# Transformer block with gated convolution, windowed attention and routed expert feed-forward

A Trainium2 kernel in Tile, and a series of changes to it. Each change is traced through the code, then its result is given.

`Dense` walks four chunks of 512 tokens through convolution, attention, projection and routing, and leaves residual rows, normalised rows and expert slot lists in DRAM. `Moe` then visits 32 experts; each has one base block of 128 token slots and, under run-time conditions, extra blocks. A weight chunk is loaded by a `sync` DMA into an `r` tile, and ScalarE and VectorE split it into the high and low halves of a `w` tile that TensorE multiplies. GpSimd gathers token rows and adds the results back into `d.h`, and a last loop normalises the output. Dependencies between instructions are tracked automatically, and a tile's slot is returned only after every accessor of that tile.

## The inputs

The reference program's inputs, by name, type and shape:

~~~text
x: float32 [1, 2048, 1024]
g_mix: float32 [1, 1024]
w_in: float32 [1, 1024, 3840]
w_dw: float32 [1, 31, 1, 512]
b_dw: float32 [1, 512]
ln_conv_g: float32 [1, 512]
ln_conv_b: float32 [1, 512]
sinks: float32 [1, 8]
w_conv_out: float32 [1, 512, 1024]
w_attn_out: float32 [1, 512, 1024]
w_out: float32 [1, 1024, 1024]
g_ffn: float32 [1, 1024]
w_group: float32 [1, 1024, 4]
b_group: float32 [1, 4]
w_expert: float32 [1, 1024, 32]
b_expert: float32 [1, 32]
w_gate: float32 [1, 32, 1024, 512]
w_up: float32 [1, 32, 1024, 512]
w_down: float32 [1, 32, 512, 1024]
g_final: float32 [1024]
~~~

## The kernel

This version passes the check below.

~~~python
from contextlib import ExitStack
import concourse.bass as bass
import concourse.tile as tile
from concourse import mybir
from concourse._compat import with_exitstack
from concourse.masks import make_identity
F32 = mybir.dt.float32
F32R = mybir.dt.float32r
BF16 = mybir.dt.bfloat16
I32 = mybir.dt.int32
AF = mybir.ActivationFunctionType
OP = mybir.AluOpType
AX = mybir.AxisListType
ENG = mybir.EngineType
PSUM = bass.MemoryType.PSUM
T, D = 2048, 1024
CC, CW = 512, 31
NH, HD, WIN = 8, 64, 128
NG, EG, NE = 4, 8, 32
FF = 512
EPS = 1e-6
TC = 512
NCH = T // TC
NT = TC // 128
RAW, WBUF, AHEAD = 8, 17, 4
FIXED = 2
NBMAX = T // 128
KD = D // 128
BIG = 1.0e30
def _f(ap):
    return ap.bitcast(F32)
def rsqrt(nc, pool, x, shape, scale, tag):
    V = nc.vector
    v = pool.tile(shape, F32, name=tag + "v")
    V.tensor_scalar(v, x, scale, EPS, op0=OP.mult, op1=OP.add)
    r = pool.tile(shape, F32, name=tag + "r")
    nc.scalar.activation(r, v, AF.Sqrt)
    V.reciprocal(r, r)
    V.tensor_tensor(v, v, r, OP.mult)
    V.tensor_tensor(v, v, r, OP.mult)
    V.tensor_scalar(v, v, -0.5, 1.5, op0=OP.mult, op1=OP.add)
    V.tensor_tensor(r, r, v, OP.mult)
    return r
class Dense:
    def __init__(self, tc, ctx, con, a, d):
        self.tc, self.nc, self.con, self.a, self.d = tc, tc.nc, con, a, d
        ec = ctx.enter_context
        self.xn = ec(tc.tile_pool(name="xn", bufs=1))
        self.gm = ec(tc.tile_pool(name="gm", bufs=24))
        self.raw = ec(tc.tile_pool(name="draw", bufs=3))
        self.whi = ec(tc.tile_pool(name="dwhi", bufs=3))
        self.wlo = ec(tc.tile_pool(name="dwlo", bufs=3))
        self.wk = ec(tc.tile_pool(name="dwk", bufs=1))
        self.sm = ec(tc.tile_pool(name="dsm", bufs=2))
        self.ps = ec(tc.tile_pool(name="dps", bufs=1, space=PSUM))
        wk = self.wk
        self.hist = wk.tile([128, 4, CW - 1], F32, name="hist")
        self.nc.vector.memset(self.hist, 0.0)
        self.khi, self.klo, self.vhi, self.vlo = [
            wk.tile([128, 128 + TC], F32R, name=n) for n in ("khi", "klo", "vhi", "vlo")]
        self.xhi, self.xlo = [self.xn.tile([128, KD, TC], F32R, name=n) for n in ("xhi", "xlo")]
        self.qhi, self.qlo = [wk.tile([128, 4, TC], F32R, name=n) for n in ("qhi", "qlo")]
    def unit(self, dt=F32):
        return self.gm.tile([128, CW - 1 + TC], dt, name="gm")
    def scratch(self):
        return self.wk.tile([128, TC], F32, name="sg", bufs=3)
    def mm(self):
        return self.ps.tile([128, 512], F32, name="mm", bufs=4)
    def tp(self):
        return self.ps.tile([128, 512], F32, name="tp", bufs=2)
    def split(self, hi, lo, src):
        self.nc.scalar.copy(hi, src)
        self.nc.vector.tensor_sub(lo, src, _f(hi))
    def weights(self, parts):
        raw = self.raw.tile([128, 1024], F32, name="raw")
        for dst, src in parts:
            self.nc.sync.dma_start(dst(raw), src)
        hi = self.whi.tile([128, 1024], F32R, name="whi")
        lo = self.wlo.tile([128, 1024], F32R, name="wlo")
        self.split(hi, lo, raw)
        return hi, lo
    def wcols(self, w, c0):
        src = w.rearrange("(k p) c -> p k c", p=128)[:, :, c0:c0 + 128]
        return self.weights([(lambda r: r.rearrange("p (k c) -> p k c", c=128), src)])
    def prod3(self, out, ws, xs):
        n = len(ws)
        for k in range(n):
            (wh, wl), (xh, xl) = ws[k], xs[k]
            for i, (w, x) in enumerate(((wh, xh), (wh, xl), (wl, xh))):
                self.nc.tensor.matmul(out, w, x, start=k == 0 and i == 0, stop=k == n - 1 and i == 2)
    def rstd(self, ss, n, cnt):
        return rsqrt(self.nc, self.sm, ss, [128, n], 1.0 / cnt, "rs")
    def norm_in(self, c):
        nc, con = self.nc, self.con
        for i in range(NT):
            x = self.wk.tile([128, D], F32, name="x", bufs=2)
            nc.sync.dma_start(x, self.a.x[c * TC + i * 128:c * TC + (i + 1) * 128, :])
            sq = self.scratch().bitcast(BF16)
            ss = self.sm.tile([128, 1], F32, name="ss")
            nc.scalar.activation(sq, x, AF.Square, accum_out=ss)
            rs = self.rstd(ss, 1, D)
            nc.vector.scalar_tensor_tensor(x, x, rs, con.gmix, op0=OP.mult, op1=OP.mult)
            for s in range(2):
                p = self.tp()
                for k in range(4):
                    nc.tensor.transpose(p[:, k * 128:(k + 1) * 128], x[:, (4 * s + k) * 128:(4 * s + k + 1) * 128],
                                        con.ident)
                dst = (slice(None), slice(4 * s, 4 * s + 4), slice(i * 128, (i + 1) * 128))
                self.split(self.xhi[dst], self.xlo[dst], p.rearrange("p (k t) -> p k t", t=128))
        self.xT = [(self.xhi[:, k, :], self.xlo[:, k, :]) for k in range(KD)]
    def proj(self, c0=None, w=None):
        if w is None:
            w = self.wcols(self.a.w_in, c0)
        hi, lo = w
        p = self.mm()
        self.prod3(p, [(hi[:, k * 128:(k + 1) * 128], lo[:, k * 128:(k + 1) * 128]) for k in range(KD)], self.xT)
        return p
    def conv_in(self, c, t):
        nc = self.nc
        pg = self.proj(CC + t * 128)
        sg = self.scratch()
        nc.scalar.activation(sg, pg, AF.Sigmoid)
        self.behind(self.CONV_STEP)
        pa = self.proj(t * 128)
        v = self.unit()
        nc.gpsimd.tensor_copy(v[:, 0:CW - 1], self.hist[:, t, :])
        nc.vector.tensor_mul(v[:, CW - 1:], pa, sg)
        nc.gpsimd.tensor_copy(self.hist[:, t, :], v[:, TC:])
        self.behind(self.CONV_STEP)
        if t == 0:
            self.acc = []
        self.bg.append(self.conv(t, v))
    CONV_STEP = 5
    def behind(self, n):
        while n and self.bg:
            try:
                next(self.bg[0])
                n -= 1
            except StopIteration:
                self.bg.pop(0)
    def qkv(self, c):
        nc, con = self.nc, self.con
        win = self.a.w_in.rearrange("(k p) c -> p k c", p=128)
        q0 = 2 * CC
        if c:
            for t in (self.khi, self.klo, self.vhi, self.vlo):
                nc.scalar.copy(t[:, 0:128], _f(t[:, TC:]))
        p = self.proj(q0 + 512)
        self.split(self.khi[:, 128:], self.klo[:, 128:], p)
        self.behind(self.CONV_STEP)
        p = self.proj(q0 + 640)
        vc = self.scratch()
        nc.scalar.copy(vc, p)
        pv = self.tp()
        for i in range(NT):
            nc.tensor.transpose(pv[:, i * 128:(i + 1) * 128], vc[:, i * 128:(i + 1) * 128], con.ident)
        self.split(self.vhi[:, 128:], self.vlo[:, 128:], pv)
        self.behind(self.CONV_STEP)
        for j in range(4):
            parts = []
            for s in range(2):
                cs = q0 + (j + 4 * s) * HD
                parts.append((lambda r, s=s: r.rearrange("p (k c) -> p k c", c=128)[:, :, s * HD:(s + 1) * HD],
                              win[:, :, cs:cs + HD]))
            p = self.proj(w=self.weights(parts))
            nc.scalar.activation(self.qhi[:, j, :], p, AF.Copy, scale=HD ** -0.5)
            nc.vector.scalar_tensor_tensor(self.qlo[:, j, :], p, HD ** -0.5, _f(self.qhi[:, j, :]),
                                           op0=OP.mult, op1=OP.subtract)
            self.behind(self.CONV_STEP)
    def conv(self, t, v):
        nc, con = self.nc, self.con
        a = self.unit()[:, :TC]
        self.acc.append(a)
        nc.vector.tensor_scalar(a, v[:, 0:TC], con.cw[:, t, 0:1], con.cw[:, t, CW:CW + 1], op0=OP.mult, op1=OP.add)
        yield
        for j in range(1, CW):
            nc.vector.scalar_tensor_tensor(a, v[:, j:j + TC], con.cw[:, t, j:j + 1], a, op0=OP.mult, op1=OP.add)
            yield
    def conv_norm(self, c):
        nc, con = self.nc, self.con
        pm = self.mm()
        for t in range(4):
            nc.tensor.matmul(pm, con.mean, self.acc[t], start=t == 0, stop=t == 3)
        for t in range(4):
            nc.vector.tensor_sub(self.acc[t], self.acc[t], pm)
        pv = self.mm()
        for t in range(4):
            sq = self.scratch()
            nc.scalar.activation(sq, self.acc[t], AF.Square)
            nc.tensor.matmul(pv, con.mean, sq, start=t == 0, stop=t == 3)
        rs, t2 = self.scratch(), self.scratch()
        nc.scalar.activation(rs, pv, AF.Sqrt, bias=con.eps)
        nc.vector.reciprocal(rs, rs)
        nc.scalar.activation(t2, rs, AF.Square)
        nc.vector.scalar_tensor_tensor(t2, pv, EPS, t2, op0=OP.add, op1=OP.mult)
        nc.vector.tensor_scalar(t2, t2, -0.5, 1.5, op0=OP.mult, op1=OP.add)
        nc.vector.tensor_mul(rs, rs, t2)
        self.y = []
        for t in range(4):
            a = self.acc[t]
            nc.vector.tensor_mul(a, a, rs)
            nc.scalar.activation(a, a, AF.Silu, bias=con.cw[:, t, CW + 2:CW + 3], scale=con.cw[:, t, CW + 1:CW + 2])
            hi, lo = self.unit(F32R)[:, :TC], self.unit(F32R)[:, :TC]
            self.split(hi, lo, a)
            self.y.append((hi, lo))
    def gate(self, j):
        g = []
        for s in range(2):
            p = self.proj(2 * CC + 768 + s * D + j * 128)
            t = self.unit()[:, :TC]
            self.nc.scalar.activation(t, p, AF.Sigmoid)
            g.append(t)
            self.behind(self.CONV_STEP)
        self.gates.append(g)
    def attend(self, c, n, kv):
        nc, con, wk, sm = self.nc, self.con, self.wk, self.sm
        first = c == 0 and n == 0
        k0 = 128 if first else 0
        ps_ = slice(64 * kv, 64 * kv + 64)
        qs = slice(n * 128, n * 128 + 128)
        ks = slice(n * 128 + k0, n * 128 + 256)
        S = wk.tile([128, 4, 256], F32, name="h", bufs=NT)
        sink = con.sinks[:, kv * 4:kv * 4 + 4]
        m = sm.tile([128, 4], F32, name="m")
        for pair in range(2):
            p = self.ps.tile([128, 2, 256], F32, name="sc", bufs=2)
            for hh in range(2):
                j = pair * 2 + hh
                ops = ((self.qhi, self.khi), (self.qhi, self.klo), (self.qlo, self.khi))
                for i, (q, k) in enumerate(ops):
                    nc.tensor.matmul(p[:, hh, k0:], q[ps_, j, qs], k[ps_, ks], start=i == 0, stop=i == 2)
            for hh in range(2):
                j = pair * 2 + hh
                nc.vector.tensor_tensor_reduce(S[:, j, k0:], p[:, hh, k0:], con.bias[:, kv * 4 + j, k0:], 1.0,
                                               sink[:, j:j + 1], OP.add, OP.max, m[:, j:j + 1])
        nm = sm.tile([128, 4], F32, name="nm")
        nc.vector.tensor_scalar(nm, m, -1.0, None, op0=OP.mult)
        den = sm.tile([128, 4], F32, name="den")
        for j in range(4):
            nc.scalar.activation(S[:, j, k0:], S[:, j, k0:], AF.Exp, bias=nm[:, j:j + 1], accum_out=den[:, j:j + 1])
        es = sm.tile([128, 4], F32, name="es")
        nc.vector.tensor_tensor(es, sink, nm, OP.add)
        nc.scalar.activation(es, es, AF.Exp)
        nc.vector.tensor_tensor(den, den, es, OP.add)
        rd = sm.tile([128, 4], F32, name="rd")
        nc.vector.reciprocal(rd, den)
        for j in range(4):
            nc.vector.tensor_scalar(S[:, j, k0:], S[:, j, k0:], rd[:, j:j + 1], None, op0=OP.mult)
        PT = {}
        for kb in range(1 if first else 0, 2):
            p = self.tp()
            for j in range(4):
                nc.tensor.transpose(p[:, j * 128:(j + 1) * 128], S[:, j, kb * 128:(kb + 1) * 128], con.ident)
            hi = wk.tile([128, 512], F32R, name="phi", bufs=2)
            lo = wk.tile([128, 512], F32R, name="plo", bufs=2)
            self.split(hi, lo, p)
            PT[kb] = (hi, lo)
        o = self.mm()
        kbs = sorted(PT)
        self.prod3(o, [(self.vhi[:, (n + kb) * 128:(n + kb + 1) * 128], self.vlo[:, (n + kb) * 128:(n + kb + 1) * 128])
                       for kb in kbs], [PT[kb] for kb in kbs])
        src = o[ps_, :].rearrange("p (j q) -> p j q", q=128)
        self.split(self.qhi[ps_, :, qs], self.qlo[ps_, :, qs], src)
    def merge_attn(self, c):
        nc = self.nc
        wao = self.a.w_attn_out.rearrange("(s j p) c -> s p j c", s=2, p=HD)
        for j in range(0, KD, 2):
            cs = slice(j * 128, (j + 2) * 128)
            r3 = lambda r: r.rearrange("p (k c) -> p k c", c=256)
            hi, lo = self.weights([(lambda r: r3(r)[0:64], wao[0, :, :, cs]), (lambda r: r3(r)[64:128], wao[1, :, :, cs])])
            for s in range(2):
                p = self.mm()
                self.prod3(p, self.wtiles(hi, lo, s), [(self.qhi[:, k, :], self.qlo[:, k, :]) for k in range(4)])
                ga = self.gates[j + s][1]
                nc.vector.tensor_mul(ga, ga, p)
    @staticmethod
    def wtiles(hi, lo, s):
        return [(hi[:, k * 256 + s * 128:k * 256 + (s + 1) * 128], lo[:, k * 256 + s * 128:k * 256 + (s + 1) * 128])
                for k in range(4)]
    def merge_conv(self, c):
        nc = self.nc
        wco = self.a.w_conv_out.rearrange("(k p) c -> p k c", p=128)
        self.mg = []
        for j in range(0, KD, 2):
            cs = slice(j * 128, (j + 2) * 128)
            hi, lo = self.weights([(lambda r: r.rearrange("p (k c) -> p k c", c=256), wco[:, :, cs])])
            for s in range(2):
                p = self.mm()
                self.prod3(p, self.wtiles(hi, lo, s), self.y)
                gc, ga = self.gates[j + s]
                nc.vector.tensor_mul(p, gc, p)
                nc.vector.tensor_add(p, ga, p)
                mh, ml = self.unit(F32R)[:, :TC], self.unit(F32R)[:, :TC]
                self.split(mh, ml, p)
                self.mg.append((mh, ml))
    def out_proj(self, c):
        nc, con, wk = self.nc, self.con, self.wk
        hs = []
        for i in range(NT):
            h = wk.tile([128, D], F32, name="h", bufs=NT)
            nc.sync.dma_start(h, self.a.x[c * TC + i * 128:c * TC + (i + 1) * 128, :])
            hs.append(h)
        wo = self.a.w_out.rearrange("(k p) c -> p k c", p=128)
        for q in range(4):
            cs = slice(q * 256, (q + 1) * 256)
            ws = []
            for s in range(2):
                hi, lo = self.weights([(lambda r: r.rearrange("p (k c) -> p k c", c=256), wo[:, 4 * s:4 * s + 4, cs])])
                ws += [(hi[:, k * 256:(k + 1) * 256], lo[:, k * 256:(k + 1) * 256]) for k in range(4)]
            for i in range(NT):
                p = self.mm()
                ts = slice(i * 128, (i + 1) * 128)
                self.prod3(p[:, :256], [(mh[:, ts], ml[:, ts]) for mh, ml in self.mg], ws)
                nc.vector.tensor_add(hs[i][:, cs], hs[i][:, cs], p[:, :256])
        ss = self.sm.tile([128, NT], F32, name="ss")
        for i in range(NT):
            rows = slice(c * TC + i * 128, c * TC + (i + 1) * 128)
            nc.sync.dma_start(self.d.h[rows, :], hs[i])
            sq = self.scratch().bitcast(BF16)
            nc.scalar.activation(sq, hs[i], AF.Square, accum_out=ss[:, i:i + 1])
        rs = self.rstd(ss, NT, D)
        for i in range(NT):
            rows = slice(c * TC + i * 128, c * TC + (i + 1) * 128)
            nc.vector.scalar_tensor_tensor(hs[i], hs[i], rs[:, i:i + 1], con.gffn, op0=OP.mult, op1=OP.mult)
            nc.sync.dma_start(self.d.xn2[rows, :], hs[i])
        self.hs = hs
    def router(self, c):
        nc, con, wk, sm = self.nc, self.con, self.wk, self.sm
        pl = self.mm()
        for k in range(KD):
            p = self.tp()
            for i in range(NT):
                nc.tensor.transpose(p[:, i * 128:(i + 1) * 128], self.hs[i][:, k * 128:(k + 1) * 128], con.ident)
            hi = wk.tile([128, 512], F32R, name="phi", bufs=2)
            lo = wk.tile([128, 512], F32R, name="plo", bufs=2)
            self.split(hi, lo, p)
            nc.tensor.matmul(pl, con.wr[:, k, :], hi, start=k == 0, stop=False)
            nc.tensor.matmul(pl, con.wr[:, k, :], lo, start=False, stop=k == KD - 1)
        lt = self.scratch()
        nc.scalar.copy(lt, pl)
        pt = self.tp()
        for i in range(NT):
            nc.tensor.matmul(pt[:, i * 36:(i + 1) * 36], lt[:, i * 128:(i + 1) * 128], con.sel, start=True, stop=True)
        L = sm.tile([128, NT, 36], F32, name="L", bufs=1)
        ptv = pt[:, 0:NT * 36].rearrange("p (i e) -> p i e", e=36)
        nc.vector.tensor_tensor(L, ptv, con.br.unsqueeze(1).to_broadcast([128, NT, 36]), OP.add)
        self.route(c, L)
    def route(self, c, L):
        nc, con, sm = self.nc, self.con, self.sm
        V = nc.vector
        def t(name, *s, dt=F32):
            return sm.tile([128, NT] + list(s), dt, name=name, bufs=1)
        def bc(ap, n):
            return ap.unsqueeze(2).to_broadcast([128, NT, n])
        def io(ap, n):
            return ap[:, 0:n].unsqueeze(1).to_broadcast([128, NT, n])
        def argmax(x, n, tag):
            mx = t(tag + "m")
            V.tensor_reduce(mx, x, AX.X, OP.max)
            eq = t(tag + "q", n)
            V.tensor_tensor(eq, x, bc(mx, n), OP.is_equal)
            V.tensor_tensor(eq, eq, io(con.iom, n), OP.mult)
            ix = t(tag + "i")
            V.tensor_reduce(ix, eq, AX.X, OP.min)
            oh = t(tag + "o", n)
            V.tensor_tensor(oh, io(con.iom, n), bc(ix, n), OP.is_equal)
            return mx, ix, oh
        gl = L[:, :, 0:NG]
        gmx, gix, goh = argmax(gl, NG, "g")
        gs = t("gs", NG)
        V.tensor_tensor(gs, gl, bc(gmx, NG), OP.subtract)
        nc.scalar.activation(gs, gs, AF.Exp)
        pg = t("pg")
        V.tensor_reduce(pg, gs, AX.X, OP.add)
        V.reciprocal(pg, pg)
        em = t("em", NG, EG)
        el = L[:, :, NG:].rearrange("p i (g e) -> p i g e", e=EG)
        for i in range(NT):
            V.tensor_tensor(em[:, i], el[:, i], goh[:, i, :].unsqueeze(2).to_broadcast([128, NG, EG]), OP.mult)
        ei = t("ei", EG)
        V.tensor_reduce(ei, em.rearrange("p i g e -> p i e g"), AX.X, OP.add)
        m1, i1, o1 = argmax(ei, EG, "a")
        e2 = t("e2", EG)
        V.scalar_tensor_tensor(e2, o1, -BIG, ei, op0=OP.mult, op1=OP.add)
        m2, i2, _ = argmax(e2, EG, "b")
        ex = t("ex")
        V.tensor_tensor(ex, m2, m1, OP.subtract)
        nc.scalar.activation(ex, ex, AF.Exp)
        r = t("r")
        V.tensor_scalar(r, ex, 1.0, None, op0=OP.add)
        V.reciprocal(r, r)
        V.tensor_tensor(r, r, pg, OP.mult)
        ent = t("ent", 2, 2, dt=I32)
        w = _f(ent)
        V.tensor_copy(w[:, :, 0, 1], r)
        V.tensor_tensor(w[:, :, 1, 1], r, ex, OP.mult)
        nc.gpsimd.iota(ent[:, :, :, 0], pattern=[[128, NT], [0, 2]], base=c * TC, channel_multiplier=1)
        eid = t("eid", 2)
        gb = t("gb")
        V.tensor_scalar(gb, gix, float(EG), float(32 * EG + 32), op0=OP.mult, op1=OP.add)
        V.tensor_tensor(eid[:, :, 0], gb, i1, OP.add)
        V.tensor_tensor(eid[:, :, 1], gb, i2, OP.add)
        oh = t("oh", 2, NE)
        for k in range(2):
            V.tensor_tensor(oh[:, :, k, :], con.io32k.unsqueeze(1).to_broadcast([128, NT, NE]), bc(eid[:, :, k], NE),
                            OP.is_equal)
        A = t("A", NE, dt=BF16)
        V.tensor_tensor(A, oh[:, :, 0, :], oh[:, :, 1, :], OP.add)
        pp = self.tp()
        for i in range(NT):
            o = pp[:, i * NE:(i + 1) * NE]
            nc.tensor.matmul(o, con.tri, A[:, i, :], start=True, stop=i == 0)
            for i2_ in range(i):
                nc.tensor.matmul(o, con.one, A[:, i2_, :], start=False, stop=i2_ == i - 1)
        o = pp[:, NT * NE:(NT + 1) * NE]
        for i in range(NT):
            nc.tensor.matmul(o, con.one, A[:, i, :], start=i == 0, stop=i == NT - 1)
        pos = t("pos", NE)
        V.tensor_tensor(pos, pp[:, 0:NT * NE].rearrange("p (i e) -> p i e", e=NE),
                        con.run.unsqueeze(1).to_broadcast([128, NT, NE]), OP.add)
        V.tensor_tensor(con.run, con.run, o, OP.add)
        for k in range(2):
            V.tensor_tensor(oh[:, :, k, :], oh[:, :, k, :], pos, OP.mult)
        sp = t("sp", 2)
        V.tensor_reduce(sp, oh, AX.X, OP.add)
        si = t("si", 2, dt=I32)
        V.tensor_copy(si, sp)
        V.tensor_scalar(si, si, 7, None, op0=OP.arith_shift_right)
        sh = t("sh", 2)
        V.tensor_copy(sh, si)
        rw = t("rw", 2)
        V.tensor_scalar(rw, eid, float(NBMAX), None, op0=OP.mult)
        V.scalar_tensor_tensor(rw, sp, float(NE * NBMAX), rw, op0=OP.mult, op1=OP.add)
        V.scalar_tensor_tensor(rw, sh, float(1 - 128 * NE * NBMAX), rw, op0=OP.mult, op1=OP.add)
        ri = t("ri", 2, dt=I32)
        V.tensor_copy(ri, rw)
        for i in range(NT):
            for k in range(2):
                st = nc.gpsimd.indirect_dma_start(
                    out=self.d.slots, out_offset=bass.IndirectOffsetOnAxis(ap=ri[:, i, k:k + 1], axis=0),
                    in_=ent[:, i, k, :], in_offset=None)
                for o in self.d.scat:
                    self.tc.declare_no_dep(st.ins, o.ins, reason="rows of another assignment")
                self.d.scat.append(st)
    def run(self):
        self.bg = []
        self.norm_in(0)
        for c in range(NCH):
            self.gates = []
            for t in range(0 if c == 0 else 2, 4):
                self.conv_in(c, t)
            self.qkv(c)
            for i in range(8):
                self.gate(i)
                if i == 6:
                    self.behind(1000)
                    self.conv_norm(c)
                self.attend(c, i // 2, i % 2)
            self.merge_attn(c)
            self.merge_conv(c)
            if c + 1 < NCH:
                self.norm_in(c + 1)
            self.out_proj(c)
            if c + 1 < NCH:
                for t in range(2):
                    self.conv_in(c + 1, t)
            self.router(c)
class Moe:
    def __init__(self, tc, ctx, con, a, d):
        self.tc, self.nc, self.con, self.a, self.d = tc, tc.nc, con, a, d
        self.order = dict((i, i) for i in range(FIXED))
        ec = ctx.enter_context
        self.raw = ec(tc.tile_pool(name="raw", bufs=RAW, reuse_waits="tile"))
        self.w = ec(tc.tile_pool(name="w", bufs=WBUF, reuse_waits="tile"))
        wk = self.wk = ec(tc.tile_pool(name="mwk", bufs=1, reuse_waits="tile"))
        self.ps = ec(tc.tile_pool(name="mps", bufs=1, space=PSUM))
        self.W, self.sl, self.code = {}, {}, {}
    def setup(self):
        wk = self.wk
        self.h = wk.tile([128, FF], F32, name="h")
        self.pidx = wk.tile([128, 1], I32, name="pidx")
        self.xb = wk.tile([128, D], F32, name="xb")
        self.xe = wk.tile([128, D], F32, name="xe")
        for t in (self.xb, self.xe):
            self.nc.gpsimd.memset(t, 0.0)
    def split(self, hi, lo, src):
        self.nc.scalar.copy(hi, src)
        self.nc.vector.tensor_sub(lo, src, _f(hi))
    def of(self, ap, i):
        e = self.order[i]
        return ap[e] if isinstance(e, int) else ap[bass.ds(e, 1)].rearrange("o r c -> (o r) c")
    def fetch(self, i, cs):
        out = []
        for c in cs if i < NE else ():
            r = self.raw.tile([128, 1024], F32, name="r")
            if c < KD:
                src = self.of((self.a.w_gate, self.a.w_up)[c % 2], i).rearrange("(k p) c -> p k c", p=128)
                self.nc.sync.dma_start(r.rearrange("p (k c) -> p k c", c=FF), src[:, c // 2 * 2:c // 2 * 2 + 2, :])
            else:
                src = self.of(self.a.w_down, i)
                self.nc.sync.dma_start(r, src[(c - KD) * 128:(c - KD + 1) * 128, :])
            w = self.w.tile([128, 2, 1024], F32R, name="w")
            self.W.setdefault(i, {})[c] = (w[:, 0, :], w[:, 1, :])
            out.append((w, r))
        return out
    def halve(self, ws):
        for w, r in ws:
            self.split(w[:, 0, :], w[:, 1, :], r)
    def load(self, i, cs):
        self.halve(self.fetch(i, cs))
    def load_slots(self, i):
        if i >= NE:
            return
        t = self.wk.tile([128, NBMAX, 2], I32, name="sl", bufs=4)
        sv = self.d.slots.rearrange("(p c) w -> p c w", p=128)
        self.code[i] = v = self.nc.values_load(self.row[0:1, i:i + 1], min_val=0, max_val=NE * NBMAX + NE - 1)
        if i not in self.order:
            self.order[i] = v % NE
        e = self.order[i]
        self.nc.sync.dma_start(t, sv[:, e * NBMAX:(e + 1) * NBMAX, :] if isinstance(e, int)
                               else sv[:, bass.ds(e * NBMAX, NBMAX), :])
        self.sl[i] = t
    def col(self, i, b):
        return self.sl[i][:, b, 0:1], _f(self.sl[i][:, b, 1:2])
    def gather(self, idx, xg):
        self.nc.gpsimd.indirect_dma_start(
            out=xg, out_offset=None, in_=self.d.xn2, in_offset=bass.IndirectOffsetOnAxis(ap=idx, axis=0),
            bounds_check=T - 1, oob_is_err=False)
    def px(self, base):
        return self.ps.tile([128, 512], F32, name="pxb" if base else "pxe", bufs=2)
    def pend_h(self, base):
        nc = self.nc
        ph = self.px(base)
        for f in range(4):
            nc.tensor.transpose(ph[:, f * 128:(f + 1) * 128], self.h[:, f * 128:(f + 1) * 128], self.con.ident)
        hi = self.wk.tile([128, 512], F32R, name="hThi")
        lo = self.wk.tile([128, 512], F32R, name="hTlo")
        self.split(hi, lo, ph)
        return hi, lo
    def down(self, W, hT):
        nc = self.nc
        py = [self.ps.tile([128, 512], F32, name=f"py{s}", bufs=1) for s in range(2)]
        for f in range(4):
            fs = slice(f * 128, (f + 1) * 128)
            whi, wlo = W[KD + f]
            for i, (h, w) in enumerate(((hT[0], whi), (hT[0], wlo), (hT[1], whi))):
                for s in range(2):
                    nc.tensor.matmul(py[s], h[:, fs], w[:, s * 512:(s + 1) * 512], start=f == 0 and i == 0,
                                     stop=f == 3 and i == 2)
        return py
    def scatter(self, py):
        y = self.wk.tile([128, D], F32, name="y", bufs=1)
        for s in range(2):
            self.nc.scalar.copy(y[:, s * 512:(s + 1) * 512], py[s])
        self.nc.gpsimd.indirect_dma_start(
            out=self.d.h, out_offset=bass.IndirectOffsetOnAxis(ap=self.pidx, axis=0), in_=y, in_offset=None,
            compute_op=OP.add)
    def block(self, e, col, xg, pend, rest=(), mid=None, after=None, base=False):
        nc, con = self.nc, self.con
        tag = "b" if base else "e"
        xhi = self.wk.tile([128, D], F32R, name="xh" + tag)
        xlo = self.wk.tile([128, D], F32R, name="xl" + tag)
        def tx(s):
            pt = self.px(base)
            for k in range(4):
                nc.tensor.transpose(pt[:, k * 128:(k + 1) * 128], xg[:, (4 * s + k) * 128:(4 * s + k + 1) * 128],
                                    con.ident)
            ss = slice(s * 512, (s + 1) * 512)
            self.split(xhi[:, ss], xlo[:, ss], pt)
        pg = self.ps.tile([128, FF], F32, name="pg", bufs=1)
        pu = self.ps.tile([128, FF], F32, name="pu", bufs=1)
        def gate_up(k0, k1):
            W = self.W[e]
            for x, part in ((xhi, 0), (xhi, 1), (xlo, 0)):
                for k in range(k0, k1):
                    st, sp = k == 0 and x is xhi and part == 0, k == KD - 1 and x is xlo
                    for p, c in ((pg, 0), (pu, 1)):
                        w = W[k // 2 * 2 + c][part]
                        nc.tensor.matmul(p, x[:, k * 128:(k + 1) * 128], w[:, k % 2 * FF:(k % 2 + 1) * FF],
                                         start=st, stop=sp)
        tx(0)
        tx(1)
        gate_up(0, 2)
        self.load(e, rest[:2])
        hT = self.pend_h(base) if pend is not None else None
        self.load(e, rest[2:KD - AHEAD])
        gate_up(2, 4)
        self.load(e, rest[KD - AHEAD:])
        if mid:
            mid()
        py = self.down(pend, hT) if pend is not None else None
        if after:
            after()
        if pend is not None:
            self.scatter(py)
        gate_up(4, KD)
        sg = self.wk.tile([128, FF], F32, name="sgm")
        nc.scalar.activation(sg, pg, AF.Silu)
        nc.vector.scalar_tensor_tensor(self.h, sg, col[1], pu, op0=OP.mult, op1=OP.mult)
        nc.gpsimd.tensor_copy(self.pidx, col[0])
    def run(self):
        tc, nc = self.tc, self.nc
        self.load_slots(0)
        self.load_slots(1)
        self.gather(self.col(0, 0)[0], self.xb)
        for e in range(NE):
            v = self.code[e]
            more = v > NE + NE - 1
            for case in tc.Switch({ENG.Pool: more}, 2):
                if case == 1:
                    self.gather(self.col(e, 1)[0], self.xe)
            nxt = []
            def early():
                self.load_slots(e + 2)
                if e + 1 < NE:
                    self.gather(self.col(e + 1, 0)[0], self.xb)
            def after():
                nxt.extend(self.fetch(e + 1, range(AHEAD)))
                for case in tc.Switch({ENG.Activation: more, ENG.DVE: more}, 2):
                    if case == 0:
                        self.halve(nxt)
            self.block(e, self.col(e, 0), self.xb, self.W.get(e - 1), range(AHEAD, 12),
                       early, after, True)
            self.W.pop(e - 1, None)
            self.extra(e, 1, v, nxt)
        self.scatter(self.down(self.W[NE - 1], self.pend_h(True)))
    def extra(self, e, b, v, nxt):
        tc = self.tc
        with tc.If(v > b * NE + NE - 1):
            if b < 4:
                def mid():
                    self.gather(self.col(e, b + 1)[0], self.xe)
                    self.halve(nxt)
                self.block(e, self.col(e, b), self.xe, self.W[e], mid=mid)
                self.extra(e, b + 1, v, ())
            else:
                with tc.For_i(4, v // NE) as i:
                    cc = self.wk.tile([128, 2], I32, name="cc")
                    self.nc.gpsimd.tensor_copy(cc, self.sl[e][:, bass.ds(i, 1), :].rearrange("p a b -> p (a b)"))
                    self.gather(cc[:, 0:1], self.xe)
                    self.block(e, (cc[:, 0:1], _f(cc[:, 1:2])), self.xe, self.W[e])
def expert_order(tc, pool, con, pt):
    nc = tc.nc
    V = nc.vector
    big = float(NE)
    kr = pool.tile([128, NE], F32, name="kr")
    V.scalar_tensor_tensor(kr, con.run, big, con.io32k, op0=OP.mult, op1=OP.add)
    V.tensor_tensor(kr, kr, con.late, OP.mult)
    nc.tensor.transpose(pt[0:NE, 0:NE], kr[0:NE, :], con.ident[0:NE, 0:NE])
    kc = pool.tile([NE, NE], F32, name="kc")
    V.tensor_copy(kc, pt[0:NE, 0:NE])
    gt = pool.tile([NE, NE], F32, name="gt")
    rk = pool.tile([NE, 4], F32, name="rk")
    V.tensor_tensor(gt, kr[0:NE, :], kc, OP.is_gt)
    V.tensor_reduce(rk[:, 0:1], gt, AX.X, OP.add)
    last = float(NE - FIXED - 1)
    V.tensor_scalar(rk[:, 1:2], rk[:, 0:1], 2.0, float(FIXED), op0=OP.mult, op1=OP.add)
    V.tensor_scalar(rk[:, 2:3], rk[:, 0:1], -2.0, 2.0 * last + 1.0 + FIXED, op0=OP.mult, op1=OP.add)
    V.tensor_tensor(rk[:, 1:2], rk[:, 1:2], rk[:, 2:3], OP.min)
    V.tensor_tensor(rk[:, 1:2], rk[:, 1:2], con.pid[0:NE, 0:1], OP.subtract)
    V.tensor_tensor(rk[:, 1:2], rk[:, 1:2], con.pid[0:NE, 1:2], OP.mult)
    V.tensor_tensor(rk[:, 1:2], rk[:, 1:2], con.pid[0:NE, 0:1], OP.add)
    q = pool.tile([NE, NE], F32, name="q")
    V.tensor_scalar(q, con.io32k[0:NE, :], rk[:, 1:2], None, op0=OP.is_equal)
    nbi = pool.tile([128, NE], I32, name="nbi")
    nbf = pool.tile([128, NE], F32, name="nbf")
    V.tensor_scalar(nbf, con.run, 127.0, None, op0=OP.add)
    V.tensor_copy(nbi, nbf)
    V.tensor_scalar(nbi, nbi, 7, None, op0=OP.arith_shift_right)
    V.tensor_copy(nbf, nbi)
    nc.tensor.transpose(pt[0:NE, NE:2 * NE], nbf[0:NE, :], con.ident[0:NE, 0:NE])
    nbc = pool.tile([NE, 1], F32, name="nbc")
    V.tensor_copy(nbc, pt[0:NE, NE:NE + 1])
    V.scalar_tensor_tensor(nbc, nbc, big, con.pid[0:NE, 0:1], op0=OP.mult, op1=OP.add)
    nc.tensor.matmul(pt[0:1, 64:64 + NE], nbc, q, start=True, stop=True)
    row = pool.tile([1, NE], I32, name="row")
    V.tensor_copy(row, pt[0:1, 64:96])
    return row
class NS:
    pass
def constants(tc, ctx, a):
    nc = tc.nc
    con = NS()
    p = ctx.enter_context(tc.tile_pool(name="con", bufs=1))
    con.pool = p
    con.ident = p.tile([128, 128], F32, name="ident")
    make_identity(nc, con.ident)
    con.eps = p.tile([128, 1], F32, name="eps")
    nc.vector.memset(con.eps, EPS)
    con.io32k = p.tile([128, NE], F32, name="io32k")
    nc.gpsimd.iota(con.io32k, pattern=[[1, NE]], base=0, channel_multiplier=0, allow_small_or_imprecise_dtypes=True)
    con.late = p.tile([128, NE], F32, name="late")
    nc.vector.memset(con.late, 1.0)
    nc.vector.memset(con.late[:, 0:FIXED], -1.0)
    con.pid = p.tile([128, 2], F32, name="pid")
    nc.gpsimd.iota(con.pid[:, 0:1], pattern=[[0, 1]], base=0, channel_multiplier=1, allow_small_or_imprecise_dtypes=True)
    nc.vector.tensor_scalar(con.pid[:, 1:2], con.pid[:, 0:1], float(FIXED), None, op0=OP.is_ge)
    con.run = p.tile([128, NE], F32, name="run")
    nc.vector.memset(con.run, 0.0)
    return con
def dense_constants(tc, ctx, con, a, dn):
    nc = tc.nc
    p = ctx.enter_context(tc.tile_pool(name="dcon", bufs=1))
    con.mean = p.tile([128, 128], F32, name="mean")
    nc.vector.memset(con.mean, 1.0 / CC)
    con.one = p.tile([128, 128], BF16, name="one")
    nc.vector.memset(con.one, 1.0)
    con.tri = p.tile([128, 128], BF16, name="tri")
    nc.gpsimd.affine_select(con.tri, con.one, [[1, 128]], OP.is_gt, 0.0, base=0, channel_multiplier=-1)
    con.bias = p.tile([128, NH, 2 * WIN], BF16, name="bias")
    con.iom = p.tile([128, EG], F32, name="iom")
    nc.gpsimd.iota(con.iom, pattern=[[1, EG]], base=-32, channel_multiplier=0, allow_small_or_imprecise_dtypes=True)
    con.sel = p.tile([128, 36], F32, name="sel")
    nc.vector.tensor_copy(con.sel, con.ident[:, 0:36])
    nc.vector.tensor_add(con.sel, con.sel, con.ident[:, 36:72])
    con.gffn = p.tile([128, D], F32, name="gffn")
    nc.scalar.dma_start(con.gffn, a.g_ffn.to_broadcast([128, D]))
    con.sinks = p.tile([128, NH], F32, name="sinks")
    nc.scalar.dma_start(con.sinks, a.sinks.to_broadcast([128, NH]))
    con.br = p.tile([128, 36], F32, name="br")
    nc.scalar.dma_start(con.br[:, 0:NG], a.b_group.to_broadcast([128, NG]))
    nc.scalar.dma_start(con.br[:, NG:], a.b_expert.to_broadcast([128, NE]))
    con.cw = p.tile([128, 4, CW + 3], F32, name="cw")
    con.gmix = p.tile([128, D], F32, name="gmix")
    nc.scalar.dma_start(con.gmix, a.g_mix.to_broadcast([128, D]))
    con.wr = p.tile([128, KD, 128], F32R, name="wr")
    rel = dn.scratch()[:, 0:2 * WIN]
    nc.gpsimd.iota(rel, pattern=[[-1, 2 * WIN]], base=WIN, channel_multiplier=1, allow_small_or_imprecise_dtypes=True)
    nc.gpsimd.affine_select(rel, rel, [[-1, 2 * WIN]], OP.is_ge, BIG, base=WIN, channel_multiplier=1)
    nc.gpsimd.affine_select(rel, rel, [[1, 2 * WIN]], OP.is_gt, BIG, base=0, channel_multiplier=-1)
    for h in range(NH):
        nc.vector.tensor_scalar(con.bias[:, h, :], rel, -2.0 ** (-8.0 * (h + 1) / NH), None, op0=OP.mult)
    rows = dn.scratch()[0:CW + 3, :]
    nc.scalar.dma_start(rows[0:CW, :], a.w_dw)
    nc.scalar.dma_start(rows[CW:CW + 1, :], a.b_dw)
    nc.scalar.dma_start(rows[CW + 1:CW + 2, :], a.ln_conv_g)
    nc.scalar.dma_start(rows[CW + 2:CW + 3, :], a.ln_conv_b)
    for t in range(4):
        pc = dn.tp()[:, 0:CW + 3]
        nc.tensor.transpose(pc, rows[:, t * 128:(t + 1) * 128], con.ident[0:CW + 3, 0:CW + 3])
        nc.vector.tensor_copy(con.cw[:, t, :], pc)
    wr = dn.scratch()[:, 0:KD * 36].rearrange("p (k c) -> p k c", c=36)
    nc.scalar.dma_start(wr[:, :, 0:NG], a.w_group.rearrange("(k p) c -> p k c", p=128))
    nc.scalar.dma_start(wr[:, :, NG:], a.w_expert.rearrange("(k p) c -> p k c", p=128))
    z = dn.scratch()[:, 0:KD * 56].rearrange("p (k c) -> p k c", c=56)
    nc.vector.memset(z, 0.0)
    nc.vector.tensor_copy(con.wr[:, :, 72:128], z)
    nc.vector.tensor_copy(con.wr[:, :, 0:36], wr)
    nc.vector.tensor_sub(con.wr[:, :, 36:72], wr, _f(con.wr[:, :, 0:36]))
@with_exitstack
def block_kernel(ctx, tc, x, g_mix, w_in, w_dw, b_dw, ln_conv_g, ln_conv_b, sinks, w_conv_out, w_attn_out, w_out,
                 g_ffn, w_group, b_group, w_expert, b_expert, w_gate, w_up, w_down, g_final, out, dbg=None):
    nc = tc.nc
    a = NS()
    a.x, a.g_mix, a.w_in, a.w_dw = x[0], g_mix, w_in[0], w_dw.rearrange("o w i c -> (o w i) c")
    a.b_dw, a.ln_conv_g, a.ln_conv_b, a.sinks = b_dw, ln_conv_g, ln_conv_b, sinks
    a.w_conv_out, a.w_attn_out, a.w_out = w_conv_out[0], w_attn_out[0], w_out[0]
    a.g_ffn, a.w_group, a.b_group, a.w_expert, a.b_expert = g_ffn, w_group[0], b_group, w_expert[0], b_expert
    a.w_gate, a.w_up, a.w_down = w_gate[0], w_up[0], w_down[0]
    d = NS()
    d.h = nc.dram_tensor("h_scratch", [T + 128, D], F32, kind="Internal").ap()
    d.xn2 = nc.dram_tensor("xn2_scratch", [T, D], F32, kind="Internal").ap()
    d.slots = nc.dram_tensor("slot_scratch", [128 * NE * NBMAX, 2], I32, kind="Internal").ap()
    d.scat = []
    con = constants(tc, ctx, a)
    sv = d.slots.rearrange("(p c) w -> p c w", p=128)
    with tc.tile_pool(name="init", bufs=1) as ip:
        e = ip.tile([128, NE * NBMAX, 2], I32, name="empty")
        nc.vector.memset(e, 0)
        nc.gpsimd.iota(e[:, :, 0], pattern=[[0, NE * NBMAX]], base=T, channel_multiplier=1)
        nc.scalar.dma_start(sv, e)
        z = ip.tile([128, D], F32, name="zero")
        nc.vector.memset(z, 0.0)
        nc.scalar.dma_start(d.h[T:T + 128, :], z)
    with ExitStack() as dctx:
        dn = Dense(tc, dctx, con, a, d)
        dense_constants(tc, dctx, con, a, dn)
        dn.run()
    with ExitStack() as mctx:
        mo = mctx.enter_context(tc.tile_pool(name="ord", bufs=1))
        m = Moe(tc, mctx, con, a, d)
        m.load(0, range(AHEAD))
        m.setup()
        m.row = expert_order(tc, mo, con, m.ps.tile([128, 512], F32, name="pxe", bufs=2))
        with tc.manual_schedule(engines={ENG.PE, ENG.Activation, ENG.DVE, ENG.Pool}):
            m.run()
    fp = ctx.enter_context(tc.tile_pool(name="fin", bufs=4))
    fc = ctx.enter_context(tc.tile_pool(name="finc", bufs=1))
    gf = fc.tile([128, D], F32, name="gf")
    nc.scalar.dma_start(gf, g_final.unsqueeze(0).to_broadcast([128, D]))
    for i in range(T // 128):
        rows = slice(i * 128, (i + 1) * 128)
        t = fp.tile([128, D], F32, name="ft")
        nc.sync.dma_start(t, d.h[rows, :])
        sq = fp.tile([128, D], F32, name="fsq", bufs=2)
        ss = fp.tile([128, 1], F32, name="fss")
        nc.scalar.activation(sq, t, AF.Square, accum_out=ss)
        rs = rsqrt(nc, fp, ss, [128, 1], 1.0 / D, "f")
        nc.vector.scalar_tensor_tensor(t, t, rs, gf, op0=OP.mult, op1=OP.mult)
        nc.sync.dma_start(out[0, rows, :], t)
_INS = ['x', 'g_mix', 'w_in', 'w_dw', 'b_dw', 'ln_conv_g', 'ln_conv_b', 'sinks', 'w_conv_out', 'w_attn_out', 'w_out',
        'g_ffn', 'w_group', 'b_group', 'w_expert', 'b_expert', 'w_gate', 'w_up', 'w_down', 'g_final']
_OUTS = [((1, 2048, 1024), 'float32')]
def kernel(**inputs):
    import numpy as _np
    import concourse.bacc as _bacc
    import concourse.tile as _tile
    from concourse import mybir as _mybir
    from concourse.bass_utils import run_bass_kernel_spmd as _run
    nc = _bacc.Bacc("TRN2", target_bir_lowering=False, num_devices=1)
    arrays, args = {}, []
    for name in _INS:
        arr = _np.ascontiguousarray(inputs[name])
        arrays[f"in_{name}_dram"] = arr
        args.append(nc.dram_tensor(f"in_{name}_dram", arr.shape, _mybir.dt.from_np(arr.dtype), kind="ExternalInput").ap())
    for i, (shape, dtype) in enumerate(_OUTS):
        dt = _mybir.dt.from_np(_np.dtype(dtype))
        args.append(nc.dram_tensor(f"out_{i}_dram", shape, dt, kind="ExternalOutput").ap())
    with _tile.TileContext(nc) as tc:
        block_kernel(tc, *args)
    r = _run(nc, [arrays], core_ids=[0])
    return r.results[0]["out_0_dram"]
~~~

## The check

Each version is built for the chip and then run in the instruction-level simulator with its race detector on. The run must end, and the outputs must be finite and agree with the reference within bounds. A version can fail by a data race (a PSUM bank conflict among them), a semaphore race, a deadlock, NaN or inf, wrong values, a read of memory that it has not written, or a refusal by the build. The simulator fills memory that was never written with NaN and refuses most reads of bytes that still belong to an earlier tile. Tile gives a tile its slot at its first write; tiles of one tag take their slots in the order in which the code first writes them, while other ready work may be reordered; a deadlock over slots is found when the kernel is built.

## Change 1, to the kernel above

~~~diff
--- before.py
+++ after.py
@@ -22,7 +22,7 @@
 TC = 512
 NCH = T // TC
 NT = TC // 128
-RAW, WBUF, AHEAD = 8, 17, 4
+RAW, WBUF, AHEAD = 5, 17, 5
 FIXED = 2
 NBMAX = T // 128
 KD = D // 128
@@ -479,9 +479,9 @@
         wk = self.wk
         self.h = wk.tile([128, FF], F32, name="h")
         self.pidx = wk.tile([128, 1], I32, name="pidx")
-        self.xb = wk.tile([128, D], F32, name="xb")
-        self.xe = wk.tile([128, D], F32, name="xe")
-        for t in (self.xb, self.xe):
+        self.xb = [wk.tile([128, D], F32, name=f"xb{i}") for i in range(2)]
+        self.xe = [wk.tile([128, D], F32, name=f"xe{i}") for i in range(2)]
+        for t in self.xb + self.xe:
             self.nc.gpsimd.memset(t, 0.0)
     def split(self, hi, lo, src):
         self.nc.scalar.copy(hi, src)
@@ -581,9 +581,9 @@
         tx(0)
         tx(1)
         gate_up(0, 2)
-        self.load(e, rest[:2])
+        self.load(e, rest[:1])
         hT = self.pend_h(base) if pend is not None else None
-        self.load(e, rest[2:KD - AHEAD])
+        self.load(e, rest[1:KD - AHEAD])
         gate_up(2, 4)
         self.load(e, rest[KD - AHEAD:])
         if mid:
@@ -602,25 +602,23 @@
         tc, nc = self.tc, self.nc
         self.load_slots(0)
         self.load_slots(1)
-        self.gather(self.col(0, 0)[0], self.xb)
+        self.gather(self.col(0, 0)[0], self.xb[0])
         for e in range(NE):
             v = self.code[e]
             more = v > NE + NE - 1
             for case in tc.Switch({ENG.Pool: more}, 2):
                 if case == 1:
-                    self.gather(self.col(e, 1)[0], self.xe)
+                    self.gather(self.col(e, 1)[0], self.xe[1])
+            if e + 1 < NE:
+                self.gather(self.col(e + 1, 0)[0], self.xb[(e + 1) % 2])
             nxt = []
-            def early():
-                self.load_slots(e + 2)
-                if e + 1 < NE:
-                    self.gather(self.col(e + 1, 0)[0], self.xb)
             def after():
                 nxt.extend(self.fetch(e + 1, range(AHEAD)))
                 for case in tc.Switch({ENG.Activation: more, ENG.DVE: more}, 2):
                     if case == 0:
                         self.halve(nxt)
-            self.block(e, self.col(e, 0), self.xb, self.W.get(e - 1), range(AHEAD, 12),
-                       early, after, True)
+            self.block(e, self.col(e, 0), self.xb[e % 2], self.W.get(e - 1), range(AHEAD, 12),
+                       lambda: self.load_slots(e + 2), after, True)
             self.W.pop(e - 1, None)
             self.extra(e, 1, v, nxt)
         self.scatter(self.down(self.W[NE - 1], self.pend_h(True)))
@@ -628,17 +626,15 @@
         tc = self.tc
         with tc.If(v > b * NE + NE - 1):
             if b < 4:
-                def mid():
-                    self.gather(self.col(e, b + 1)[0], self.xe)
-                    self.halve(nxt)
-                self.block(e, self.col(e, b), self.xe, self.W[e], mid=mid)
+                self.gather(self.col(e, b + 1)[0], self.xe[(b + 1) % 2])
+                self.block(e, self.col(e, b), self.xe[b % 2], self.W[e], mid=lambda: self.halve(nxt))
                 self.extra(e, b + 1, v, ())
             else:
                 with tc.For_i(4, v // NE) as i:
                     cc = self.wk.tile([128, 2], I32, name="cc")
                     self.nc.gpsimd.tensor_copy(cc, self.sl[e][:, bass.ds(i, 1), :].rearrange("p a b -> p (a b)"))
-                    self.gather(cc[:, 0:1], self.xe)
-                    self.block(e, (cc[:, 0:1], _f(cc[:, 1:2])), self.xe, self.W[e])
+                    self.gather(cc[:, 0:1], self.xe[0])
+                    self.block(e, (cc[:, 0:1], _f(cc[:, 1:2])), self.xe[0], self.W[e])
 def expert_order(tc, pool, con, pt):
     nc = tc.nc
     V = nc.vector
@@ -779,7 +775,7 @@
     with ExitStack() as mctx:
         mo = mctx.enter_context(tc.tile_pool(name="ord", bufs=1))
         m = Moe(tc, mctx, con, a, d)
-        m.load(0, range(AHEAD))
+        m.load(0, range(5))
         m.setup()
         m.row = expert_order(tc, mo, con, m.ps.tile([128, 512], F32, name="pxe", bufs=2))
         with tc.manual_schedule(engines={ENG.PE, ENG.Activation, ENG.DVE, ENG.Pool}):
~~~

The change sets `RAW` and `AHEAD` to 5, doubles `xb` and `xe`, and issues each gather, except the first and those in the `For_i`, before the block preceding its use. Two things are to be checked: whether each block reads the `xb` or `xe` buffer that its own gather filled, with no earlier reader still pending, and whether the five chunks of `nxt` fit the `r` and `w` slots until `halve` ends.

Block `e` transposes `self.xb[e % 2]`, filled by the gather one iteration earlier (for `e = 0`, by the one before the loop), while the gather ahead of it writes `xb[(e + 1) % 2]`. That buffer's last readers are the transposes in block `e - 1`, traced earlier, so the tracked dependency orders them. Its index tile was loaded by `load_slots` in block `e - 1`, or before the loop. For extra blocks, the `Switch` fills `xe[1]` for `b = 1`; each level then fills `xe[(b + 1) % 2]` and reads `xe[b % 2]`. The `For_i` body gathers into `xe[0]` and reads `xe[0]`. All four buffers are zeroed, so rows a gather skips stay finite.

`after` fetches five `r` tiles, held until the `halve` in `extra`, against five slots. No other `r` tile is written in between: `load` calls with `rest` precede `after()`, and extra blocks have an empty `rest`. In `w`, 12 + 5 = 17 equals `WBUF`, and chunks 8 to 11 of `W[e - 1]` have their last reader in `self.down(pend, hT)`, ahead of `after()`. Three fewer `r` tiles free 12 KiB per partition, and the two new buffers take 8 KiB. `rest` is chunks 5 to 11, sliced as 5, then 6 and 7, then 8 to 11, each loaded once before use.

Verdict: it passes the check.

Result: the version passed the check.

## Change 2, to the kernel above

~~~diff
--- before.py
+++ after.py
@@ -22,7 +22,7 @@
 TC = 512
 NCH = T // TC
 NT = TC // 128
-RAW, WBUF, AHEAD = 8, 17, 4
+RAW, WBUF, AHEAD = 5, 18, 6
 FIXED = 2
 NBMAX = T // 128
 KD = D // 128
~~~

The change sets `RAW` to 5, `WBUF` to 18 and `AHEAD` to 6, altering both pool depths and how many chunks `after` prefetches. Two things are to be checked: whether the `r` tiles written by one `fetch` in `after` can all hold slots before `halve` reads any, and whether the slices of `rest` in `block` load each remaining chunk before `gate_up` uses it.

`after` calls `self.fetch(e + 1, range(AHEAD))`, which issues six DMAs into six `r` tiles, and the pool has five slots. Each tile of `nxt` has readers in two places: `halve` in the `Switch`, and `halve(nxt)` in `mid` under `tc.If(v > b * NE + NE - 1)`. A slot returns only after all of a tile's accessors.

At `e = 0`, chunks 0 to 4 of expert 1 take the five slots. Chunk 5's DMA waits for one of them. Releasing any of the five waits for the `If`, which is scheduled as one unit without outside work between. The unit reads chunk 5 too, so it waits for that DMA, and the circle closes. The earlier `m.load(0, range(AHEAD))` escapes this, because there each tile's only reader is its own split.

The slices are sound: `rest` is chunks 6 to 11, `rest[:2]` gives 6 and 7 before `gate_up(4, KD)`, `rest[2:2]` is empty, and `rest[2:]` gives 8 to 11 before the next `down`. The build stops on the `r` slots.

Verdict: it deadlocks.

Result: the version deadlocked.

~~~text
DeadlockException: Deadlock detected!
Tile r_11834 (needed by I-11835, InstDMACopy from kernel.py::498) is waiting for a slot of tag 'r' (without tag= or offset=, a tile's tag is its name) of pool 'raw' (bufs=5); all of that tag's slots are held by r_11819, r_11822, r_11825, r_11828, r_11831.
If the tiles on a line above must be live at the same time, raise bufs= for their tag or give some of them another tag.
  line 819, in kernel: with _tile.TileContext(nc) as tc:
~~~

## Change 3, to the kernel above

~~~diff
--- before.py
+++ after.py
@@ -22,7 +22,7 @@
 TC = 512
 NCH = T // TC
 NT = TC // 128
-RAW, WBUF, AHEAD = 8, 17, 4
+RAW, WBUF, AHEAD = 6, 18, 4
 FIXED = 2
 NBMAX = T // 128
 KD = D // 128
~~~

The change lowers `RAW` from 8 to 6 and raises `WBUF` from 17 to 18, leaving `AHEAD` at 4. Two things are to be checked: whether the `raw` and `w` pools at their new depths fit in SBUF beside the other pools, and whether six `r` slots cover the chunks `after` fetches when `halve` is deferred to `mid` in `extra`.

An `r` tile takes 4 KiB per partition and a `w` tile 8 KiB. The two pools need 6 × 4 + 18 × 8 = 168 KiB, the same as 8 × 4 + 17 × 8. The `mwk` tiles add about 36.6 KiB and the `con` and `ord` pools about 1.9 KiB, while the dense pools are closed by then. That makes about 206.4 KiB, under the roughly 208 KiB that the Trainium skill's page "SBUF — State Buffer" gives as usable.

`after` fetches four chunks. When `more` holds, the `Switch` skips `halve`, and the reads happen in `mid` inside the `If` of `extra`; since both places are accessors, the four `r` tiles keep their slots until then. Four of six slots are enough. Nothing else must get an `r` slot in that span: the `load` calls of the base block come before `after()`, with their own splits releasing the tiles, and extra blocks have an empty `rest`. The `w` tiles live there are the twelve of `W[e]` and four for `e + 1`, 16 of 18.

Verdict: it passes the check.

Result: the version passed the check.

## Change 4, on top of change 3

~~~diff
--- before.py
+++ after.py
@@ -22,7 +22,7 @@
 TC = 512
 NCH = T // TC
 NT = TC // 128
-RAW, WBUF, AHEAD = 6, 18, 4
+RAW, WBUF, AHEAD = 4, 18, 6
 FIXED = 2
 NBMAX = T // 128
 KD = D // 128
~~~

The change lowers `RAW` from 6 to 4 and raises `AHEAD` from 4 to 6, keeping `WBUF` at 18. Two things are to be checked: whether the prefetched `w` tiles find slots while extra blocks still read `W[e]`, and whether the `r` tiles that `after` fetches can all be written before the `halve` that releases them.

Extra blocks of expert `e` receive `self.W[e]` as `pend` and index `self.W[e]` in `gate_up`, so twelve `w` tiles stay live through `extra`. The prefetch adds six, and 12 + 6 = 18 equals `WBUF`. The four `down` chunks of `W[e - 1]` lose their last reader in `self.down(pend, hT)`, ahead of `after()`. The `w` tiles find slots.

The `r` pool has four slots, and `self.fetch(e + 1, range(AHEAD))` now writes six tiles. At `e = 0`, chunks 0 to 3 of expert 1 fill the pool, and chunk 4's DMA needs a fifth slot. The `halve` in the `Switch` is not the last accessor: `mid` in `extra` reads the same tiles inside `tc.If(v > b * NE + NE - 1)`.

A slot is therefore released only past that `If`. The `If` is one scheduling unit whose `halve(nxt)` reads chunks 0 to 5, so it cannot be placed until chunk 4's DMA has been. That DMA waits for the slot, the slot for the `If`, and the `If` for the DMA: no order exists.

Verdict: it deadlocks.

Result: the version deadlocked.

~~~text
DeadlockException: Deadlock detected!
Tile r_11831 (needed by I-11832, InstDMACopy from kernel.py::498) is waiting for a slot of tag 'r' (without tag= or offset=, a tile's tag is its name) of pool 'raw' (bufs=4); all of that tag's slots are held by r_11819, r_11822, r_11825, r_11828.
If the tiles on a line above must be live at the same time, raise bufs= for their tag or give some of them another tag.
  line 819, in kernel: with _tile.TileContext(nc) as tc:
~~~
